# A change to a kernel

A Trainium2 kernel in Tile. Each change is traced through the code before it is run; then its result is given, and at the end why.

## The inputs

From the reference program:

~~~python
D_MODEL = 2048
BATCH = 1
SEQ = 256
DEPTH = 2
N_MIXERS = 2
N_RET_LAYERS = (DEPTH + 1) // 2
N_MLA_LAYERS = DEPTH // 2
RET_QK_DIM = 256
RET_HEADS = D_MODEL // RET_QK_DIM
RET_V_DIM = 2 * RET_QK_DIM
RET_QK = RET_HEADS * RET_QK_DIM
RET_VD = RET_HEADS * RET_V_DIM
RET_IN = 2 * RET_QK + 2 * RET_VD
RET_CHUNK = 128
MLA_NOPE = 128
MLA_ROPE = 64
MLA_V = 128
MLA_HEADS = D_MODEL // MLA_V
MLA_Q_LORA = D_MODEL // 4
MLA_KV_LORA = 512
MLA_IN = MLA_Q_LORA + MLA_KV_LORA + MLA_ROPE
MLA_Q_BLOCK = 128
D_FF = -(-8 * D_MODEL // (3 * 256)) * 256
ROPE_THETA = 10000.0
NORM_EPS = 1e-6
POS_OFFSET_MAX = 4096
kernel_name = "hybrid_retention_mla_swiglu_sandwich"
_drawn_inputs = setup_inputs
def setup_inputs(seed: int = 0) -> dict:
    key = jax.random.key(seed)
    ks = jax.random.split(key, 17)
    f32 = jnp.float32
    def w(k, shape, fan_in):
        return jax.random.normal(k, shape, f32) * (fan_in ** -0.5)
    def gain(k, shape):
        return 1.0 + 0.02 * jax.random.normal(k, shape, f32)
    x = jax.random.normal(ks[0], (BATCH, SEQ, D_MODEL), f32)
    positions = (jnp.arange(SEQ, dtype=jnp.int32)[None, :]
                 + jax.random.randint(ks[1], (BATCH, 1), 0, POS_OFFSET_MAX, dtype=jnp.int32))
    return {
        "x": x,
        "positions": positions,
        "norm_mix_pre": gain(ks[2], (DEPTH, D_MODEL)),
        "norm_mix_post": gain(ks[3], (DEPTH, D_MODEL)),
        "norm_ffn_pre": gain(ks[4], (DEPTH, D_MODEL)),
        "norm_ffn_post": gain(ks[5], (DEPTH, D_MODEL)),
        "ret_w_in": w(ks[6], (N_RET_LAYERS, D_MODEL, RET_IN), D_MODEL),
        "ret_gn_g": gain(ks[7], (N_RET_LAYERS, RET_VD)),
        "ret_w_out": w(ks[8], (N_RET_LAYERS, RET_VD, D_MODEL), RET_VD),
        "mla_w_in": w(ks[9], (N_MLA_LAYERS, D_MODEL, MLA_IN), D_MODEL),
        "mla_g_q": gain(ks[10], (N_MLA_LAYERS, MLA_Q_LORA)),
        "mla_g_kv": gain(ks[11], (N_MLA_LAYERS, MLA_KV_LORA)),
        "mla_w_uq": w(ks[12], (N_MLA_LAYERS, MLA_Q_LORA, MLA_HEADS * (MLA_NOPE + MLA_ROPE)), MLA_Q_LORA),
        "mla_w_ukv": w(ks[13], (N_MLA_LAYERS, MLA_KV_LORA, MLA_HEADS * (MLA_NOPE + MLA_V)), MLA_KV_LORA),
        "mla_w_out": w(ks[14], (N_MLA_LAYERS, MLA_HEADS * MLA_V, D_MODEL), MLA_HEADS * MLA_V),
        "ffn_w_gu": w(ks[15], (DEPTH, D_MODEL, 2 * D_FF), D_MODEL),
        "ffn_w_down": w(ks[16], (DEPTH, D_FF, D_MODEL), D_FF),
    }
def setup_inputs(seed=0):
    import zlib
    import numpy as np
    out = dict(_drawn_inputs(seed))
    spreads = {}
    factors = {'norm_ffn_post': 3.124, 'mla_g_q': 5.276, 'mla_g_kv': 3.812}
    for name, (base, spread) in spreads.items():
        noise = np.random.default_rng([zlib.crc32(name.encode()), seed]).standard_normal(out[name].shape)
        drawn = base * np.exp(spread * noise) if base else spread * noise
        out[name] = __import__('jax').numpy.asarray(drawn.astype(out[name].dtype))
    for name, factor in factors.items():
        out[name] = (out[name] * factor).astype(out[name].dtype)
    return out
~~~

## The kernel

This version passes the check below. Parts that the changes do not touch are left out, as marked.

~~~python
import math
from contextlib import ExitStack
import concourse.bass as bass
import concourse.tile as tile
from concourse import mybir
from concourse._compat import with_exitstack
F32 = mybir.dt.float32
F32R = mybir.dt.float32r
I32 = mybir.dt.int32
AF = mybir.ActivationFunctionType
ALU = mybir.AluOpType
PSUM = bass.MemoryType.PSUM
P = 128
SEQ = 256
D = 2048
DT = D // P
NT = SEQ // P
EPS = 1e-6
RH, RK, RV = 8, 256, 512
FF = 5632
AH, NOPE, ROPE, AV = 16, 128, 64, 128
QD = NOPE + ROPE
LORA = 512
NF_R, NF_M = RK // 2, ROPE // 2
NF = NF_R + NF_M
G_MIX, G_FFN, G_GN, G_Q, G_KV = 0, 32, 64, 96, 100
NG = 104
GU_SEVENS = (3, 4)
DN_SEVENS = (2, 5, 8, 11, 14, 17)
RTO_SEVENS = (2, 6, 10)
QK_SEVENS, VG_SEVENS = 2, 3
C_INV, C_ID, C_MASK, C_TWICE = 0, NF, NF + P, NF + 3 * P
C_DEC = C_TWICE + ROPE
NC = C_DEC + RH * 3 * P
MAGIC = 1.5 * 2.0**23
def _split_two_pi():
    parts, rest = [], 2.0 * math.pi
    for _ in range(3):
        unit = 2.0 ** (math.floor(math.log2(rest)) - 11)
        part = math.floor(rest / unit) * unit
        parts.append(part)
        rest -= part
    return parts
@with_exitstack
def trunk(
    ctx: ExitStack,
    tc: tile.TileContext,
    x: bass.AP,
    pos: bass.AP,
    gains: bass.AP,
    consts: bass.AP,
    g_mix_post: bass.AP,
    g_ffn_post: bass.AP,
    ret_qk: bass.AP,
    ret_vg: bass.AP,
    ret_out: bass.AP,
    mla_c: bass.AP,
    mla_kr: bass.AP,
    mla_up: bass.AP,
    mla_out: bass.AP,
    w_gu: bass.AP,
    w_down: bass.AP,
    out: bass.AP,
):
    nc = tc.nc
    nc.scalar.preload_act_table_set("silu_and_others")
    sb = ctx.enter_context(tc.tile_pool(name="sb", bufs=1))
    ps = ctx.enter_context(tc.tile_pool(name="ps", bufs=1, space=PSUM))
    def mm_bank(name):
        return ps.tile([P, 512], F32, tag="mm", bufs=6, name=name)
    def misc_bank(name):
        return ps.tile([P, 512], F32, tag="misc", bufs=2, name=name)
    junk = sb.tile([P, 512], mybir.dt.bfloat16, tag="junk", name="junk")
# ... lines 74 to 76 left out
    def use(n):
        for _ in range(n):
            nc.tensor.matmul(warm, idle[:, 0:P], idle, start=True, stop=True)
    use(7)
    xs = sb.tile([P, NT, D], F32, tag="xs", name="xs")
    cst = sb.tile([P, C_DEC], F32, tag="cst", name="cst")
    gcol = sb.tile([P, NG], F32, tag="gcol", name="gcol")
    pos_i = sb.tile([P, NT], I32, tag="posi", name="pos_i")
# ... lines 85 to 90 left out
    mhalf = sb.tile([P, 8], F32, tag="mhalf", name="mhalf")
    nc.vector.memset(mhalf, -0.5)
    def small(n, tag, bufs, name):
        return sb.tile([P, n], F32, tag=tag, bufs=bufs, name=name)
    def rsqrt(v, n, tag, bufs, name):
        r = small(n, tag, bufs, name)
        nc.gpsimd.tensor_tensor(out=r, in0=v, in1=mhalf[:, 0:n], op=ALU.pow)
        return r
    def squares(src, acc):
        n = src.shape[-1]
        nc.scalar.activation(out=junk[:, 0:n], in_=src, func=AF.Square, accum_out=acc)
    steps, order = [0], [0]
    todo = []
    def later(k, fn):
        order[0] += 1
        todo.append((steps[0] + k, order[0], fn))
    def step():
        steps[0] += 1
        while True:
            due = sorted(x for x in todo if x[0] < steps[0])
            if not due:
                return
            todo.remove(due[0])
            due[0][2]()
    cos_t = sb.tile([P, NT, NF], F32, tag="cos", name="cos_t")
    sin_t = sb.tile([P, NT, NF], F32, tag="sin", name="sin_t")
    def rotary_tables():
        with tc.tile_pool(name="rot", bufs=1) as rp:
            posf = rp.tile([P, NT], F32, name="posf")
            nc.vector.tensor_copy(out=posf, in_=pos_i)
            ang = rp.tile([P, NT, NF], F32, tag="rot", bufs=7, name="ang")
# ... lines 122 to 125 left out
            def rounded(src, scale, name):
                a = rp.tile([P, NT, NF], F32, tag="rot", bufs=7, name=f"{name}_a")
                nc.vector.tensor_scalar(
                    a, src, scalar1=scale, scalar2=MAGIC, op0=ALU.mult, op1=ALU.add
                )
                b = rp.tile([P, NT, NF], F32, tag="rot", bufs=7, name=f"{name}_b")
                nc.vector.tensor_scalar(b, a, scalar1=-MAGIC, scalar2=None, op0=ALU.add)
                return b
            k = rounded(ang, 1.0 / (2.0 * math.pi), "k")
            kh = rounded(k, 1.0 / 4096.0, "kh")
            kl = rp.tile([P, NT, NF], F32, tag="rot", bufs=7, name="kl")
# ... lines 137 to 140 left out
            for n, part in enumerate(_split_two_pi()):
                for m, (count, factor) in enumerate(((kh, 4096.0), (kl, 1.0))):
                    nxt = rp.tile([P, NT, NF], F32, tag="rot", bufs=7, name=f"r{n}{m}")
# ... lines 144 to 148 left out
            rc = rp.tile([P, NT, NF], F32, tag="rot", bufs=7, name="rc")
            nc.vector.tensor_scalar(rc, r, scalar1=lim, scalar2=-lim, op0=ALU.min, op1=ALU.max)
            ra = rp.tile([P, NT, NF], F32, tag="rot", bufs=7, name="ra")
            nc.vector.scalar_tensor_tensor(
                out=ra, in0=rc, scalar=-1.0, in1=rc, op0=ALU.mult, op1=ALU.max
            )
            rb = rp.tile([P, NT, NF], F32, tag="rot", bufs=7, name="rb")
# ... lines 156 to 160 left out
    tp7 = ctx.enter_context(tc.tile_pool(name="tp7", bufs=1))
    wp = ctx.enter_context(tc.tile_pool(name="wp", bufs=1))
    RAW, WB, MV = 4, 5, 6
    def split(hi, lo, src, g=None):
        if g is None:
            nc.scalar.copy(out=hi, in_=src)
            nc.vector.tensor_sub(out=lo, in0=src, in1=hi.bitcast(F32))
        else:
            nc.scalar.activation(out=hi, in_=src, func=AF.Copy, scale=g)
            nc.vector.scalar_tensor_tensor(
                out=lo, in0=src, scalar=g, in1=hi.bitcast(F32), op0=ALU.mult, op1=ALU.subtract
            )
    def weights(load, parts, name):
        raw = wp.tile([P, 1024], F32, tag="raw", bufs=RAW, name=f"{name}_raw")
        load(raw)
        hi = wp.tile([P, 1024], F32R, tag="whi", bufs=WB, name=f"{name}_hi")
        lo = wp.tile([P, 1024], F32R, tag="wlo", bufs=WB, name=f"{name}_lo")
        for a, n, g in parts:
            split(hi[:, a : a + n], lo[:, a : a + n], raw[:, a : a + n], g)
        return hi, lo, raw
    def gain(col, kt):
        return None if col is None else gcol[:, col + kt : col + kt + 1]
    def left_sums(a00, a01, a10, a11, sums, hi, lo):
        nc.vector.tensor_sub(out=sums[:, 0], in0=a10, in1=a11)
        nc.vector.tensor_sub(out=sums[:, 1], in0=sums[:, 0], in1=a00)
        nc.vector.tensor_sub(out=sums[:, 2], in0=a00, in1=a10)
        nc.vector.tensor_add(out=sums[:, 3], in0=sums[:, 1], in1=a01)
        split(hi, lo, sums)
    def right_sums(raw0, raw1, name):
# ... lines 190 to 192 left out
        ta = tp7.tile([P, 1024], F32, tag="tsum", bufs=2, name=f"{name}_ta")
        tb = tp7.tile([P, 1024], F32, tag="tsum", bufs=2, name=f"{name}_tb")
# ... lines 195 to 199 left out
        for both, src, n in ((ta, (1, 3), "a"), (tb, (2, 4), "b")):
            hi = wp.tile([P, 1024], F32R, tag="whi", bufs=WB, name=f"{name}_t{n}hi")
            lo = wp.tile([P, 1024], F32R, tag="wlo", bufs=WB, name=f"{name}_t{n}lo")
# ... lines 203 to 209 left out
    ):
        cols = [(0, 512), (512, 512)]
        if banks is None:
            banks = [[mm_bank(f"{name}_b{t}{c}") for c in range(2)] for t in range(NT)]
        else:
            cols = banks[1]
            banks = banks[0]
# ... lines 217 to 219 left out
        def product(bank, a, b):
            for i, j in ((0, 0), (0, 1), (1, 0)):
                plan.append(("mm", bank, lambda a=a, i=i: a()[i], lambda b=b, j=j: b()[j]))
        def run(t, kt, cs):
            for i, j in ((0, 0), (0, 1), (1, 0)):
                for c in cs:
                    a, n = cols[c]
                    plan.append((
                        "mm", (t, c), lambda kt=kt, c=c, i=i: lhs(kt, t, c)[i],
                        lambda kt=kt, a=a, n=n, j=j: w[kt][j][:, a : a + n],
                    ))
        def runs(t, some, by_bank):
            if by_bank:
                for c in range(2):
                    for kt in some:
                        run(t, kt, (c,))
                    if t == 1 and c == 0 and between is not None:
                        plan.append(("do", lambda: between(banks)))
            else:
                for kt in some:
                    run(t, kt, (0, 1))
        def load_one(kt):
            step()
            w[kt] = load(kt, True) if kt % 2 == 0 and kt // 2 in sevens else load(kt)
        def sums(p):
            w["t", p] = right_sums(w[2 * p][2], w[2 * p + 1][2], f"{name}_w{p}")
        def m_banks():
            for i, bank in ((1, mm_bank), (6, mm_bank), (5, misc_bank), (7, misc_bank)):
                ms[i] = bank(f"{name}_m{i}")
        def seven(p, final):
            k0, k1 = 2 * p, 2 * p + 1
            def b(kt, c):
                return lambda: tuple(x[:, c * 512 : (c + 1) * 512] for x in w[kt][:2])
# ... lines 253 to 258 left out
            }
            for i in (1, 6, 5, 7, 2, 3, 4) if final else (1, 2, 3, 5, 7, 6, 4):
                product(*m[i])
        parts = {}
        def combine():
            def kept(n):
                return wp.tile([P, 512], F32, tag="mv", bufs=MV, name=f"{name}_mv{n}")
            m1, u, v = kept(0), kept(1), kept(2)
            nc.scalar.copy(out=m1, in_=ms[1])
            nc.vector.tensor_add(out=u, in0=ms[6], in1=m1)
            nc.vector.tensor_add(out=v, in0=ms[7], in1=u)
            nc.vector.tensor_sub(out=u, in0=ms[5], in1=u)
            x = tp7.tile([P, 1024], F32, tag="tsum", bufs=2, name=f"{name}_mx")[:, 0:512]
            nc.vector.tensor_sub(out=x, in0=ms[5], in1=v)
            parts.update({(0, 0): m1, (0, 1): u, (1, 0): v, (1, 1): x})
        def add(t, c):
            src = parts[t, c]
            nc.vector.tensor_tensor(out=banks[t][c], in0=banks[t][c], in1=src, op=ALU.add)
        def adds(t):
            for c in range(2):
                plan.append(("add", (t, c), lambda c=c: add(t, c)))
        sevens = sorted(sevens)
        after = 2 * sevens[-1] + 2 if sevens else kts
        held = [[], []]
        for kt in range(kts):
# ... lines 284 to 304 left out
            pairs = after <= kt < after + 4 and kt % 2 == after % 2
            if last or lead <= kt + 1 < kts - max(skew - 1, 0) and not pairs:
                runs(1, held[1], last and skew > 1)
                held[1] = []
        carry_out(plan, banks, cols, ms)
        return banks
    def carry_out(plan, banks, cols, ms):
        begun, added = set(), {}
        ends = {}
        for n, e in enumerate(plan):
            if e[0] == "add":
                added[e[1]] = added.get(e[1], 0) + 1
            elif e[0] == "mm":
                ends[e[1], added.get(e[1], 0)] = n
        added = {}
        for n, e in enumerate(plan):
            if e[0] == "do":
                e[1]()
            elif e[0] == "add":
                e[2]()
                added[e[1]] = added.get(e[1], 0) + 1
            else:
                bank = e[1]
                out = banks[bank[0]][bank[1]][:, 0 : cols[bank[1]][1]] if isinstance(bank, tuple) else ms[bank]
                nc.tensor.matmul(
                    out, e[2](), e[3](), start=bank not in begun,
# ... lines 331 to 333 left out
    def first_sevens(lhs, kts, w, g, name, n, left):
# ... lines 335 to 337 left out
        plan = []
        raw1, t2, wt, last = {}, {}, {}, {}
        def mm(bank, a, b):
            for i, j in ((0, 0), (0, 1), (1, 0)):
                plan.append(("mm", bank, lambda i=i: a()[i], lambda j=j: b()[j]))
        def parts(nm):
            hi = wp.tile([P, 1024], F32R, tag="whi", bufs=WB, name=f"{name}_{nm}hi")
            lo = wp.tile([P, 1024], F32R, tag="wlo", bufs=WB, name=f"{name}_{nm}lo")
            return hi, lo
        def half(x, i):
            return tuple(y[:, i * 512 : (i + 1) * 512] for y in x)
        def begin(p):
            step()
            raw = wp.tile([P, 1024], F32, tag="raw", bufs=RAW, name=f"{name}_s0")
            nc.sync.dma_start(out=raw, in_=w[g, 2 * p])
            step()
            raw1[p] = r1 = sb.tile([P, 1024], F32, tag="y4", bufs=4, name=f"{name}_s1")
            nc.sync.dma_start(out=r1, in_=w[g, 2 * p + 1])
            b00, b01, b11 = raw[:, 0:512], raw[:, 512:1024], r1[:, 512:1024]
            ta = tp7.tile([P, 1024], F32, tag="tsum", bufs=2, name=f"{name}_ta")
            t2[p] = wp.tile([P, 512], F32, tag="mv", bufs=MV, name=f"{name}_t2")
            b, a = parts("b"), parts("a")
            nc.vector.tensor_add(out=ta[:, 0:512], in0=b00, in1=b01)
            nc.vector.tensor_add(out=t2[p], in0=ta[:, 0:512], in1=b11)
            split(*half(b, 0), b00)
            split(*half(b, 1), t2[p])
            nc.vector.tensor_add(out=ta[:, 512:1024], in0=b01, in1=b11)
            split(*a, ta)
            wt["b", p], wt["a", p] = b, a
        def rest(p):
            wt["c", p] = parts("c")
            split(*wt["c", p], raw1[p])
        def fourth(p):
            if p % 2 == 0:
                last[0] = parts("d")
            nc.vector.tensor_add(out=t2[p], in0=t2[p], in1=raw1[p][:, 0:512])
            wt["d", p] = half(last[0], p % 2)
            split(*wt["d", p], t2[p])
        kept = {}
        def copy_first():
            kept["m1"] = wp.tile([P, 512], F32, tag="mv", bufs=MV, name=f"{name}_mv0")
            nc.scalar.copy(out=kept["m1"], in_=banks[0][0])
        def sum_u():
            kept["u"] = wp.tile([P, 512], F32, tag="mv", bufs=MV, name=f"{name}_mv1")
            nc.vector.tensor_add(out=kept["u"], in0=banks[0][1], in1=kept["m1"])
        def sum_v():
            nc.vector.tensor_tensor(out=banks[1][0], in0=banks[1][0], in1=kept["u"], op=ALU.add)
            nc.scalar.copy(out=kept["m1"], in_=banks[1][0])
        def sum_c01():
            nc.vector.tensor_tensor(out=banks[0][1], in0=banks[1][1], in1=kept["u"], op=ALU.subtract)
        def sum_c11():
            nc.vector.tensor_tensor(out=banks[1][1], in0=banks[1][1], in1=kept["m1"], op=ALU.subtract)
        def s(p, i):
            return lambda: tuple(x[:, i] for x in left(p))
        for p in range(n):
            k0, k1 = 2 * p, 2 * p + 1
            plan.append(("do", lambda p=p: begin(p)))
            mm((0, 0), lambda k0=k0: lhs(k0, 0, 0), lambda p=p: half(wt["b", p], 0))
            if p == n - 1:
                plan.append(("add", (0, 0), copy_first))
            mm((0, 1), s(p, 1), lambda p=p: half(wt["b", p], 1))
            if p == n - 1:
                plan.append(("do", sum_u))
            mm((1, 0), s(p, 2), lambda p=p: half(wt["a", p], 1))
            if p == n - 1:
                plan.append(("add", (1, 0), sum_v))
            mm((1, 1), s(p, 0), lambda p=p: half(wt["a", p], 0))
        plan.append(("add", (0, 1), sum_c01))
        plan.append(("add", (1, 1), sum_c11))
        for p in range(n):
            plan.append(("do", lambda p=p: rest(p)))
            mm((0, 0), lambda p=p: lhs(2 * p + 1, 0, 0), lambda p=p: half(wt["c", p], 0))
        for p in range(n):
            mm((0, 1), s(p, 3), lambda p=p: half(wt["c", p], 1))
        for p in range(n):
            plan.append(("do", lambda p=p: fourth(p)))
            mm((1, 0), lambda p=p: lhs(2 * p + 1, 1, 0), lambda p=p: wt["d", p])
        tiles = {}
        def one(kt):
            step()
            tiles[kt] = load(kt)
        for kt in range(2 * n, kts):
            plan.append(("do", lambda kt=kt: one(kt)))
            for t in range(NT):
                for i, j in ((0, 0), (0, 1), (1, 0)):
                    for c in range(2):
                        plan.append((
                            "mm", (t, c), lambda kt=kt, t=t, c=c, i=i: lhs(kt, t, c)[i],
                            lambda kt=kt, c=c, j=j: tiles[kt][j][:, c * 512 : (c + 1) * 512],
                        ))
        carry_out(plan, banks, cols, {})
        return banks
    def tile_load(w, g, name, halves=0):
        def load(kt, first_half=False):
            n = 512 if kt < halves or first_half else 1024
            def dma(raw):
                for a in range(0, 1024, 512 if kt < halves else 1024):
                    m = 512 if kt < halves else 1024
                    nc.sync.dma_start(out=raw[:, a : a + m], in_=w[g, kt, :, a : a + m])
            parts = [(a, n, None) for a in range(0, 512 if first_half else 1024, n)]
            return weights(dma, parts, f"{name}_w{kt}")
        return load
    hp = ctx.enter_context(tc.tile_pool(name="hp", bufs=1))
    hT = hp.tile([P, DT, 2, NT, P], F32R, tag="hT", name="hT")
    PIECES = ((0, 2), (2, 2), (4, 4), (8, 4), (12, 4))
    watch = [None]
    def watched(pairs):
        made, held, tiles = {}, {}, [None]
        def seen(t, k0, n, part):
            for p in range(pairs):
                if k0 <= 2 * p < k0 + n:
                    held[t, p] = part[:, 2 * p - k0], part[:, 2 * p - k0 + 1]
                    if (1 - t, p) in held:
                        f, hi, lo = tiles[0](len(made))
                        left_sums(*held[0, p], *held[1, p], f, hi, lo)
                        made[p] = hi, lo
        watch[0] = seen
        return made, tiles
    def norm_piece(t, i, ssq, col):
        k0, n = PIECES[i]
        tp = misc_bank(f"htp{t}{i}")
        for j in range(n):
            nc.tensor.transpose(
                tp[:, j * P : (j + 1) * P], xs[:, t, (k0 + j) * P : (k0 + j + 1) * P], ident
            )
        ks = slice(k0, k0 + n)
        part = wp.tile([P, 512], F32, tag="mv", bufs=MV, name=f"hx{t}{i}")
        part = part[:, 0 : n * P].rearrange("p (j q) -> p j q", j=n)
        nc.vector.tensor_tensor(
            out=part, in0=tp[:, 0 : n * P].rearrange("p (j q) -> p j q", j=n),
            in1=gcol[:, col + k0 : col + k0 + n][:, :, None].to_broadcast([P, n, P]), op=ALU.mult,
        )
        split(hT[:, ks, 0, t, :], hT[:, ks, 1, t, :], part)
        if watch[0] is not None:
            watch[0](t, k0, n, part)
        later(1, lambda: squares(xs[:, t, k0 * P : (k0 + n) * P], ssq[:, i : i + 1]))
    def rms(ssq, n, tag, name):
        s = small(1, "s1", 4, f"{name}_s")
        nc.vector.tensor_reduce(out=s, in_=ssq, axis=mybir.AxisListType.X, op=ALU.add)
        v = small(1, "v1", 4, f"{name}_v")
        nc.vector.tensor_scalar(v, s, scalar1=1.0 / n, scalar2=EPS, op0=ALU.mult, op1=ALU.add)
        return rsqrt(v, 1, tag, 4, f"{name}_r")
    def h_lhs(kt, t, c):
        return hT[:, kt, 0, t, :], hT[:, kt, 1, t, :]
    rx_next = [None] * NT
    gu_next = [None]
    NEXT = ((1, 0, 2), (3, 1, 0), (3, 1, 1), (4, 1, 2), (5, 0, 3), (6, 1, 3), (8, 0, 4), (9, 1, 4))
    def next_input(make, ssq, name, col):
        def piece(t, i):
            make(t, i)
            norm_piece(t, i, ssq[t], col)
            if i == len(PIECES) - 1:
                later(2, lambda: rx_next.__setitem__(t, rms(ssq[t], D, "rx", f"{name}{t}")))
        return piece
    def closing(act, kts, w, g_post, col, name, gain_tile, skew=4, sevens=(), sums=None):
# ... lines 493 to 497 left out
        def parted(half, b):
            ah = wp.tile([P, 2, NT, P], F32R, tag="ah", bufs=3, name=f"{name}_ah")
            al = wp.tile([P, 2, NT, P], F32R, tag="al", bufs=3, name=f"{name}_al")
            a = act(2 * b, 2)
            split(ah, al, a)
            parts[half, b] = ah, al
            if b in sevens:
                f, hi, lo = sums()
                left_sums(a[:, 0, 0], a[:, 1, 0], a[:, 0, 1], a[:, 1, 1], f, hi, lo)
                parts["s", half, b] = hi, lo
        def update(t, k0, n):
            sl = slice(k0 * P, (k0 + n) * P)
            nc.vector.scalar_tensor_tensor(
                out=xs[:, t, sl], in0=yg[t, k0 // 8][:, k0 % 8 * P : (k0 % 8 + n) * P], scalar=r[t], in1=xs[:, t, sl],
                op0=ALU.mult, op1=ALU.add,
            )
        def finish(t):
            for c in range(4):
                sl = slice(c * 512, (c + 1) * 512)
                update(t, 4 * c, 4)
                nc.sync.dma_start(out=ov[:, t, sl], in_=xs[:, t, sl])
        if not last:
            nxt = [small(len(PIECES), "nxt", 4, f"{name}_nx{t}") for t in range(NT)]
            piece = next_input(lambda t, i: update(t, *PIECES[i]), nxt, f"{name}_x", col)
        parted(0, 0)
        for half in range(2):
            def lhs(kt, t, c):
                ah, al = parts[half, kt // 2]
                return ah[:, kt % 2, t, :], al[:, kt % 2, t, :]
            slices = tile_load(w, half, f"{name}{half}")
            def load(kt, *first_half):
                if kt == 8:
                    gp[0] = gain_tile(f"{name}_gp")
                    nc.sync.dma_start(
                        out=gp[0], in_=g_post[half * 1024 : (half + 1) * 1024].partition_broadcast(P)
                    )
                if kt % 2 == 0:
                    if kt + 2 < kts:
                        parted(half, kt // 2 + 1)
                    elif half == 0:
                        parted(1, 0)
                return slices(kt, *first_half)
            def stats(banks, t):
                for c in range(2):
                    col = half * 2 + c
                    squares(banks[t][c], ssq[t][:, col : col + 1])
                    if col == 2:
# ... lines 545 to 558 left out
            def scaled(banks, t):
                yg[t, half] = y = sb.tile([P, 1024], F32, tag="y4", bufs=4, name=f"{name}_y{t}")
                for c in range(2):
                    sl = slice(c * 512, (c + 1) * 512)
                    nc.vector.tensor_tensor(out=y[:, sl], in0=banks[t][c], in1=gp[0][:, sl], op=ALU.mult)
            def first_done(banks):
                stats(banks, 0)
                if last:
                    scaled(banks, 0)
                    finish(0)
                else:
                    piece(0, 0)
                    piece(0, 1)
                    scaled(banks, 0)
            banks = group(
                lhs, kts, load, f"{name}{half}", skew=skew if half else 0, tail=2 if half else 0,
                between=first_done if half else None, sevens=sevens,
                left=lambda p, half=half: parts["s", half, p],
            )
            if half:
                stats(banks, 1)
                scaled(banks, 1)
            else:
                for t in range(NT):
                    stats(banks, t)
                    scaled(banks, t)
        if last:
            finish(1)
        else:
            for k, t, i in NEXT:
                later(k, lambda t=t, i=i: piece(t, i))
    def retention():
        first = [small(len(PIECES), "nxt", 4, f"first{t}") for t in range(NT)]
        def load_x(c, t):
            nc.sync.dma_start(
                out=xs[:, t, c * 512 : (c + 1) * 512], in_=xv[:, t, c * 512 : (c + 1) * 512]
            )
        def load_constants():
            nc.sync.dma_start(out=pos_i, in_=pos)
            nc.sync.dma_start(out=cst[:, 0:C_ID], in_=consts[:, 0:C_ID])
            nc.sync.dma_start(out=cst[:, C_MASK:C_DEC], in_=consts[:, C_MASK:C_DEC])
        def tiles(n):
            f = wp.tile([P, 4, P], F32, tag="mv", bufs=MV, name="rxf")
            hi = wp.tile([P, 4, P], F32R, tag="ah", bufs=3, name="rxh")
            lo = wp.tile([P, 4, P], F32R, tag="al", bufs=3, name="rxl")
            return f, hi, lo
        ins, where = watched(max(QK_SEVENS, VG_SEVENS))
        where[0] = tiles
        load_x(0, 0)
        later(0, lambda: norm_piece(0, 0, first[0], G_MIX))
        later(0, lambda: norm_piece(0, 1, first[0], G_MIX))
        later(0, lambda: use(3))
        nc.sync.dma_start(out=gcol, in_=gains)
        for k, c, t in ((1, 0, 1), (2, 1, 0), (3, 1, 1), (5, 2, 0), (6, 2, 1), (8, 3, 0), (9, 3, 1)):
            later(k, lambda c=c, t=t: load_x(c, t))
        later(10, load_constants)
        for k, t, i in (
            (2, 1, 0), (2, 1, 1), (3, 0, 2), (3, 1, 2),
            (7, 0, 3), (7, 1, 3), (10, 0, 4), (10, 1, 4),
        ):
            later(k, lambda t=t, i=i: norm_piece(t, i, first[t], G_MIX))
        def qk_group(gq):
            name = f"rqk{gq}"
            if gq:
                return first_sevens(h_lhs, DT, ret_qk, gq, name, QK_SEVENS, lambda p: ins[p])
            return group(h_lhs, DT, tile_load(ret_qk, gq, name, 1), name, lead=3)
        def vg_group(h):
            return first_sevens(h_lhs, DT, ret_vg, h, f"rvg{h}", VG_SEVENS, lambda p: ins[p])
        with tc.tile_pool(name="rt_s", bufs=1) as sp:
            scores = {}
            def rotated(banks, rope_c, rope_s, rp):
                res = []
                for t in range(NT):
                    bc = rope_c[:, t, :][:, None, None, :].to_broadcast([P, 2, 2, NF_R])
                    bs = rope_s[:, t, :][:, None, None, :].to_broadcast([P, 2, 2, NF_R])
                    ab = []
                    for c in range(2):
                        v = banks[t][c].rearrange("p (h two f) -> p h two f", h=2, two=2)
                        a = rp.tile([P, 2, 2, NF_R], F32, tag="ra", bufs=2, name="rope_a")
                        b = rp.tile([P, 2, 2, NF_R], F32, tag="rb", bufs=2, name="rope_b")
                        nc.vector.tensor_tensor(out=a, in0=v, in1=bc, op=ALU.mult)
                        nc.vector.tensor_tensor(out=b, in0=v, in1=bs, op=ALU.mult)
                        ab.append((a, b))
                    for a, b in ab:
                        o = rp.tile([P, 2, 2, NF_R], F32, tag="ro", bufs=4, name="rope_o")
                        nc.vector.tensor_sub(out=o[:, :, 0, :], in0=a[:, :, 0, :], in1=b[:, :, 1, :])
                        nc.vector.tensor_add(out=o[:, :, 1, :], in0=b[:, :, 0, :], in1=a[:, :, 1, :])
                        res.append(o.rearrange("p h two f -> p (h two) f"))
                return res
            def head_scores(gq, rot, rp):
                dec = rp.tile([P, 2, 3 * P], F32, tag="dec", bufs=1, name=f"dec{gq}")
                nc.sync.dma_start(
                    out=dec,
                    in_=consts[:, C_DEC + gq * 6 * P : C_DEC + (gq + 1) * 6 * P].rearrange(
                        "p (h c) -> p h c", h=2
                    ),
                )
                qkT = rp.tile([P, 2, 4, NT, P], F32, tag="qkT", bufs=1, name=f"qkT{gq}")
                def transposes(t, c):
                    tp = misc_bank(f"rtp{gq}{t}{c}")
                    for j in range(4):
                        nc.tensor.transpose(tp[:, j * P : (j + 1) * P], rot[2 * t + c][:, j, :], ident)
                    nc.scalar.copy(
                        out=qkT[:, c, :, t, :], in_=tp.rearrange("p (j q) -> p j q", j=4)
                    )
                def products(h2):
# ... lines 665 to 672 left out
                    pr = sp.tile([P, 3 * P], F32, tag="pr", bufs=RH, name=f"pr{gq}{h2}")
# ... lines 674 to 682 left out
            with tc.tile_pool(name="rt_q", bufs=1) as rp:
                rope_c = rp.tile([P, NT, NF_R], F32, name="rope_c")
                rope_s = rp.tile([P, NT, NF_R], F32, name="rope_s")
# ... lines 686 to 698 left out
            with tc.tile_pool(name="rt_v", bufs=1) as rp:
                yT = rp.tile([P, RH * 4, NT, P], F32, name="yT")
                def mixed(h, t, pr, v, sg):
# ... lines 702 to 707 left out
                    for n, (left, right) in enumerate(terms):
                        nc.tensor.matmul(y, left, right, start=n == 0, stop=n == len(terms) - 1)
                    st = rp.tile([P, 6], F32, tag="bst", bufs=4, name="bst")
                    nc.vector.bn_stats(out=st, in_=y)
                    mv = rp.tile([P, 2], F32, tag="bmv", bufs=4, name="bmv")
                    nc.vector.bn_aggr(out=mv, in_=st)
                    ve = rp.tile([P, 1], F32, tag="bve", bufs=4, name="bve")
                    nc.vector.tensor_scalar(ve, mv[:, 1:2], scalar1=EPS, scalar2=None, op0=ALU.add)
                    rs = rsqrt(ve, 1, "grs", 4, "grs")
                    z = rp.tile([P, RV], F32, tag="z", bufs=2, name="z")
# ... lines 718 to 722 left out
                    def transposes():
                        tp = misc_bank(f"ztp{h}{t}")
                        for j in range(4):
                            nc.tensor.transpose(
                                tp[:, j * P : (j + 1) * P], z[:, j * P : (j + 1) * P], ident
                            )
                        for j in range(4):
                            nc.scalar.activation(
                                out=yT[:, h * 4 + j, t, :], in_=tp[:, j * P : (j + 1) * P], func=AF.Copy,
                                scale=gain(G_GN, h * 4 + j),
                            )
                    later(10, transposes)
                for h in range(RH):
                    if h:
                        banks = vg_group(h)
                    vh = rp.tile([P, NT, RV], F32R, tag="vh", bufs=1, name=f"vh{h}")
                    vl = rp.tile([P, NT, RV], F32R, tag="vl", bufs=1, name=f"vl{h}")
                    ph = rp.tile([P, 3 * P], F32R, tag="ph", bufs=1, name=f"ph{h}")
                    pl = rp.tile([P, 3 * P], F32R, tag="pl", bufs=1, name=f"pl{h}")
                    split(ph, pl, scores[h])
                    sg = rp.tile([P, NT, RV], F32, tag="sg", bufs=1, name=f"sg{h}")
                    for t in range(NT):
                        split(vh[:, t, :], vl[:, t, :], banks[t][0], rx[t])
                        nc.scalar.activation(
                            out=sg[:, t, :], in_=banks[t][1], func=AF.Silu, scale=rx[t]
                        )
                    for t in range(NT):
                        later(2 + t, lambda h=h, t=t, pr=(ph, pl), v=(vh, vl), sg=sg: mixed(h, t, pr, v, sg))
                def sums():
                    both = ("vh", "vl")[sums.n % 2]
                    sums.n += 1
                    s = rp.tile([P, 2, 4, P], F32R, tag=both, bufs=1, name="rs")
                    f = wp.tile([P, 4, P], F32, tag="mv", bufs=MV, name="rsf")
                    return f, s[:, 0], s[:, 1]
                sums.n = 0
                gu_next[0] = watched(max(GU_SEVENS))
                closing(
                    lambda k0, n: yT[:, k0 : k0 + n], RH * 4, ret_out, g_mix_post[0], G_FFN, "rto",
                    lambda name: rp.tile([P, 1024], F32, tag="sg", bufs=1, name=name), sevens=RTO_SEVENS, sums=sums,
                )
    def swiglu(i):
        with tc.tile_pool(name=f"ff{i}", bufs=1) as fp:
            aT = fp.tile([P, FF // P, NT, P], F32, name=f"aT{i}")
            def transposes(j, t, a):
                tp = misc_bank(f"ftp{i}{j}{t}")
                for b in range(4):
                    nc.tensor.transpose(tp[:, b * P : (b + 1) * P], a[:, b * P : (b + 1) * P], ident)
                nc.scalar.copy(
                    out=aT[:, j * 4 : j * 4 + 4, t, :], in_=tp.rearrange("p (j q) -> p j q", j=4)
                )
            def sums(n=0):
                f = wp.tile([P, 4, P], F32, tag="mv", bufs=MV, name=f"sf{i}")
                if n < 2:
                    hi = fp.tile([P, 4, P], F32R, tag="sa", bufs=4, name=f"sh{i}")
                    lo = fp.tile([P, 4, P], F32R, tag="sa", bufs=4, name=f"sl{i}")
                else:
                    hi = wp.tile([P, 4, P], F32R, tag="ah", bufs=3, name=f"sh{i}")
                    lo = wp.tile([P, 4, P], F32R, tag="al", bufs=3, name=f"sl{i}")
                return f, hi, lo
            ins, where = gu_next[0]
            where[0] = sums
            for j in range(FF // 512):
                name = f"gu{i}_{j}"
                if j:
                    banks = first_sevens(
                        h_lhs, DT, w_gu[i], j, name, GU_SEVENS[j % len(GU_SEVENS)], lambda p: ins[p]
                    )
                else:
                    banks = group(h_lhs, DT, tile_load(w_gu[i], j, name), name, lead=4)
                watch[0] = None
                both = fp.tile([P, NT, 512], F32, tag="fa", bufs=1, name="fa")
                for t in range(NT):
                    sg = fp.tile([P, 512], F32, tag="fsg", bufs=2, name="fsg")
                    nc.scalar.activation(out=sg, in_=banks[t][0], func=AF.Silu, scale=rx_next[t])
                    a = both[:, t, :]
                    nc.vector.scalar_tensor_tensor(
                        out=a, in0=banks[t][1], scalar=rx_next[t], in1=sg, op0=ALU.mult, op1=ALU.mult
                    )
                    later(2 + t, lambda j=j, t=t, a=a: transposes(j, t, a))
            closing(
                lambda k0, n: aT[:, k0 : k0 + n], FF // P, w_down[i], g_ffn_post[i],
                None if i else G_MIX + DT, f"dn{i}",
                lambda name: fp.tile([P, 1024], F32, tag="fa", bufs=1, name=name), sevens=DN_SEVENS, sums=sums,
            )
    def mla():
        with tc.tile_pool(name="ml", bufs=1) as mp:
            oT = mp.tile([P, AH, NT, P], F32, name="oT")
            c_hi = mp.tile([P, 8, NT, P], F32R, name="c_hi")
            c_lo = mp.tile([P, 8, NT, P], F32R, name="c_lo")
            krT = mp.tile([P, 2, NT, P], F32, name="krT")
            nc.vector.memset(krT, 0.0)
            scale = {}
            def rotate(pool, src, c, s, n, dst, name):
                bc = c[:, None, None, :].to_broadcast([P, n, 2, NF_M])
                bs = s[:, None, None, :].to_broadcast([P, n, 2, NF_M])
                a = pool.tile([P, n, 2, NF_M], F32, tag="ra", bufs=2, name=f"{name}a")
                b = pool.tile([P, n, 2, NF_M], F32, tag="rb", bufs=2, name=f"{name}b")
                nc.vector.tensor_tensor(out=a, in0=src, in1=bc, op=ALU.mult)
                nc.vector.tensor_tensor(out=b, in0=src, in1=bs, op=ALU.mult)
                nc.vector.tensor_sub(out=dst[:, :, 0, :], in0=a[:, :, 0, :], in1=b[:, :, 1, :])
                nc.vector.tensor_add(out=dst[:, :, 1, :], in0=b[:, :, 0, :], in1=a[:, :, 1, :])
            with tc.tile_pool(name="ml_c", bufs=1) as cp:
                kr_raw = cp.tile([P, DT, ROPE], F32, name="kr_raw")
                kr_w = cp.tile([P, DT, 2, ROPE], F32R, name="kr_w")
                krp = cp.tile([P, 2, NT, P], F32, name="krp")
                def kr_weights():
                    nc.sync.dma_start(out=kr_raw, in_=mla_kr)
                    for kt in range(DT):
                        split(
                            kr_w[:, kt, 0, :], kr_w[:, kt, 1, :], kr_raw[:, kt, :]
                        )
                later(10, kr_weights)
                cs = {}
                def kept(banks, t):
                    for c in range(2):
                        cv = cp.tile([P, LORA], F32, tag="cv", bufs=4, name=f"cv{t}{c}")
                        if c:
                            nc.vector.tensor_copy(out=cv, in_=banks[t][c])
                        else:
                            nc.scalar.copy(out=cv, in_=banks[t][c])
                        cs[t, c] = cv
                def latents(t, c):
                    tp = misc_bank(f"ctp{t}{c}")
                    for j in range(4):
                        nc.tensor.transpose(
                            tp[:, j * P : (j + 1) * P], cs[t, c][:, j * P : (j + 1) * P], ident
                        )
                    k4 = slice(4 * c, 4 * c + 4)
                    split(c_hi[:, k4, t, :], c_lo[:, k4, t, :], tp.rearrange("p (j q) -> p j q", j=4))
                def first_done(banks):
                    kept(banks, 0)
                    for c in range(2):
                        latents(0, c)
                banks = group(
                    h_lhs, DT, tile_load(mla_c, 0, "mc"), "mc", lead=4, skew=4, tail=2,
                    between=first_done,
                )
                kept(banks, 1)
                kr_bank = mm_bank("kr")
                for kt in range(DT):
                    nc.tensor.matmul(
                        kr_bank, kr_w[:, kt].rearrange("p a c -> p (a c)"),
                        hT[:, kt].rearrange("p a t q -> p (a t q)"), start=kt == 0, stop=kt == DT - 1,
                    )
                nc.scalar.copy(out=krp, in_=kr_bank.rearrange("p (a t q) -> p a t q", a=2, t=NT))
                for c in range(2):
                    later(2, lambda c=c: latents(1, c))
                for t in range(NT):
                    rx = rx_next[t]
                    sq = mp.tile([P, 2], F32, tag="csq", bufs=2, name=f"csq{t}")
                    for c in range(2):
                        squares(cs[t, c], sq[:, c : c + 1])
                    r2 = mp.tile([P, 1], F32, tag="r2", bufs=2, name="r2")
# ... lines 876 to 878 left out
                    v = mp.tile([P, 2], F32, tag="cvar", bufs=2, name="cvar")
                    nc.vector.tensor_scalar(v, sq, scalar1=r2, scalar2=EPS, op0=ALU.mult, op1=ALU.add)
                    rr = rsqrt(v, 2, "crs", 2, f"crs{t}")
                    s = mp.tile([P, 2], F32, tag="cscl", bufs=2, name=f"cscl{t}")
                    nc.vector.tensor_scalar(s, rr, scalar1=rx, scalar2=None, op0=ALU.mult)
                    sqs = mp.tile([P, 1], F32, tag="cqs", bufs=2, name=f"cqs{t}")
# ... lines 885 to 888 left out
                    for what, r in (("k", rx), ("q", sqs)):
                        for nm, src in (("c", cos_t), ("s", sin_t)):
                            tb = mp.tile([P, NF_M], F32, name=f"tab{what}{nm}{t}")
# ... lines 892 to 896 left out
                def rotary_key():
                    tp = misc_bank("krtp")
                    for t in range(NT):
# ... lines 900 to 904 left out
                        kr2 = cp.tile([P, 2, 2, NF_M], F32, tag="kr2", bufs=2, name=f"kr2{t}")
# ... lines 906 to 920 left out
                def pair_products(hp):
                    name = f"uq{hp}"
                    def load(kt):
                        def dma(raw):
                            nc.sync.dma_start(out=raw[:, 0 : 2 * QD + 512], in_=mla_up[hp, kt])
                        return weights(
                            dma, [(0, 2 * QD, gain(G_Q, kt)), (2 * QD, 512, gain(G_KV, kt))], f"{name}_w{kt}"
                        )
                    def lhs(kt, t, c):
                        return c_hi[:, c * 4 + kt, t, :], c_lo[:, c * 4 + kt, t, :]
                    qb = [[mm_bank(f"q{hp}{t}{c}") for c in range(2)] for t in range(NT)]
                    return group(
                        lhs, 4, load, name, lead=2 if hp else 4, banks=(qb, [(0, 2 * QD), (2 * QD, 512)])
                    )
                qb = pair_products(0)
            with tc.tile_pool(name="ml_a", bufs=1) as ap:
                def attention(hp, qb):
                    qkT = ap.tile([P, 4, NT, P], F32, tag="aqkT", bufs=1, name=f"aqkT{hp}")
                    qrT = ap.tile([P, NT, P], F32, tag="aqrT", bufs=1, name=f"aqrT{hp}")
                    kvs, qns = [], []
                    qr = ap.tile([P, NT, 2, 2, NF_M], F32, tag="qr", bufs=2, name="qr")
                    for t in range(NT):
                        sqs, skv, tabs = scale[t]
                        q4 = qb[t][0][:, 0 : 2 * QD].rearrange("p (h c) -> p h c", h=2)
                        qn = ap.tile([P, 2, NOPE], F32, tag="qn", bufs=2, name="qn")
# ... lines 946 to 950 left out
                        kv = ap.tile([P, 2, NOPE + AV], F32, tag=f"kv{t}", bufs=2, name=f"kv{t}")
# ... lines 952 to 956 left out
                    def transposes(t):
                        tp = misc_bank(f"atp{hp}{t}")
                        for h in range(2):
                            nc.tensor.transpose(tp[:, h * P : (h + 1) * P], qns[t][:, h, :], ident)
                        for h in range(2):
                            nc.tensor.transpose(
                                tp[:, (2 + h) * P : (3 + h) * P], kvs[t][:, h, 0:NOPE], ident
                            )
                        nc.vector.tensor_copy(
                            out=qkT[:, :, t, :], in_=tp.rearrange("p (j q) -> p j q", j=4)
                        )
                    def rotary():
                        tp = misc_bank(f"artp{hp}")
                        for t in range(NT):
                            nc.tensor.transpose(
                                tp[:, t * P : (t + 1) * P],
                                qr[:, t].rearrange("p h two f -> p (h two f)"), ident,
                            )
                        nc.scalar.copy(out=qrT, in_=tp[:, 0 : 2 * P].rearrange("p (t q) -> p t q", t=NT))
                    ps_ = {}
                    def scores(h):
# ... lines 978 to 989 left out
                        mx = ap.tile([P, 2], F32, tag="mx", bufs=4, name="mx")
                        sums = ap.tile([P, 2], F32, tag="sums", bufs=4, name="sums")
                        e = ap.tile([P, 3 * P], F32, tag="ex", bufs=2, name="ex")
                        for t, sl in ((1, slice(0, 2 * P)), (0, slice(2 * P, 3 * P))):
                            nc.vector.tensor_reduce(
                                out=mx[:, t : t + 1], in_=sc[:, sl], axis=mybir.AxisListType.X,
                                op=ALU.max, negate=True,
                            )
                            nc.scalar.activation(
# ... lines 999 to 1001 left out
                        ri = ap.tile([P, 2], F32, tag="ri", bufs=4, name="ri")
# ... lines 1003 to 1008 left out
                    def mixed(h):
# ... lines 1010 to 1012 left out
                                tp[:, b * P : (b + 1) * P], ps_[h][:, a * P : (a + 1) * P], ident
                            )
                        pT = ap.tile([P, 3 * P], F32, tag="pT", bufs=2, name="pT")
                        nc.vector.tensor_copy(out=pT, in_=tp[:, 0 : 3 * P])
                        def values():
                            o = misc_bank(f"ao{hp}{h}")
                            nc.tensor.matmul(
                                o[:, 0 : 2 * P], kvs[0][:, h, NOPE:], pT[:, 0 : 2 * P], start=True, stop=False
                            )
                            nc.tensor.matmul(
                                o[:, P : 2 * P], kvs[1][:, h, NOPE:], pT[:, 2 * P : 3 * P], start=False, stop=True
                            )
                            nc.scalar.copy(
                                out=oT[:, hp * 2 + h, :, :],
                                in_=o[:, 0 : 2 * P].rearrange("p (t q) -> p t q", t=2),
                            )
                        later(1, values)
                    later(1, lambda: transposes(0))
                    later(1, lambda: transposes(1))
                    later(1, rotary)
                    for h in range(2):
                        later(2 + h, lambda h=h: scores(h))
                        later(4 + h, lambda h=h: mixed(h))
                for hp in range(AH // 2):
                    if hp:
                        qb = pair_products(hp)
                    attention(hp, qb)
                gu_next[0] = watched(max(GU_SEVENS))
                closing(
                    lambda k0, n: oT[:, k0 : k0 + n], AH, mla_out, g_mix_post[1], G_FFN + DT, "mlo",
                    lambda name: ap.tile([P, 1024], F32, tag="aqkT", bufs=1, name=name),
                )
    retention()
    swiglu(0)
    mla()
    swiglu(1)
def _constants():
    import numpy as np
    inv = np.concatenate(
        [
            (10000.0 ** (-np.arange(0, d, 2, dtype=np.float64) / d)).astype(np.float32)
            for d in (RK, ROPE)
        ]
    )
    c = np.zeros((P, NC), np.float32)
    c[:, C_INV : C_INV + NF] = inv
    c[:, C_ID : C_ID + P] = np.eye(P)
    c[:, C_TWICE : C_TWICE + ROPE] = np.tile(np.eye(ROPE), (2, 1))
    i = np.arange(P)
    diag = np.where(i[None, :] <= i[:, None], 0.0, -1e30)
    c[:, C_MASK : C_MASK + P] = diag
    c[:, C_MASK + P : C_MASK + 2 * P] = diag
    rel = i[None, :] - i[:, None]
    for h in range(RH):
        lg = float(np.log1p(-np.exp2(np.float32(-5.0 - h))))
        inner = np.where(rel >= 0, np.exp(lg * np.maximum(rel, 0)), 0.0)
        across = np.exp(lg * (rel + P))
        c[:, C_DEC + h * 3 * P : C_DEC + (h + 1) * 3 * P] = (
# ... lines 1071 to 1073 left out
def kernel(**inputs):
# ... lines 1075 to 1087 left out
    def sliced(w, n):
        k = w.shape[0] // P
        return np.ascontiguousarray(w.reshape(k, P, -1, n).transpose(2, 0, 1, 3))
    def paired(w):
        k = w.shape[0] // P
        w = w.reshape(k, P, 2, -1, 512).transpose(3, 0, 1, 2, 4)
        return np.ascontiguousarray(w).reshape(-1, k, P, 1024)
    arrays = {
# ... lines 1096 to 1101 left out
        "ret_qk": paired(a["ret_w_in"][0][:, : 2 * D]),
        "ret_vg": paired(a["ret_w_in"][0][:, 2 * D :]),
        "ret_out": sliced(a["ret_w_out"][0], 1024),
        "mla_c": sliced(a["mla_w_in"][0][:, : 2 * LORA], 1024),
        "mla_kr": np.ascontiguousarray(
            a["mla_w_in"][0][:, 2 * LORA :].reshape(DT, P, ROPE).transpose(1, 0, 2)
        ),
        "mla_up": np.concatenate(
            [sliced(a["mla_w_uq"][0], 2 * QD), sliced(a["mla_w_ukv"][0], 512)], axis=-1
        ),
        "mla_out": sliced(a["mla_w_out"][0], 1024),
        "w_gu": np.stack([paired(w) for w in a["ffn_w_gu"]]),
        "w_down": np.stack([sliced(w, 1024) for w in a["ffn_w_down"]]),
    }
# ... lines 1116 to 1118 left out
    args = [
        nc.dram_tensor(n, v.shape, mybir.dt.from_np(v.dtype), kind="ExternalInput").ap()
        for n, v in arrays.items()
    ]
    o = nc.dram_tensor("out", (SEQ, D), F32, kind="ExternalOutput").ap()
# ... lines 1124 to 1128 left out
~~~

## The check

Each version is built for the chip and then run in the instruction-level simulator with its race detector on. The run must end, and the outputs must be finite and agree with the reference within bounds. A version can fail by a data race, a semaphore race, a deadlock, NaN or inf, wrong values, a read of memory that it has not written, or a refusal by the build. The simulator fills memory that was never written with NaN and refuses most reads of bytes that still belong to an earlier tile. Tile gives a tile its slot at its first write; tiles of one tag take their slots in the order in which the code first writes them, while other ready work may be reordered; a deadlock over slots is found when the kernel is built.

## Change 1, to the kernel above

~~~diff
--- before.py
+++ after.py
@@ -25,10 +25,10 @@
 NF = NF_R + NF_M
 G_MIX, G_FFN, G_GN, G_Q, G_KV = 0, 32, 64, 96, 100
 NG = 104
-GU_SEVENS = (3, 4)
+GU_SEVENS = 4
 DN_SEVENS = (2, 5, 8, 11, 14, 17)
 RTO_SEVENS = (2, 6, 10)
-QK_SEVENS, VG_SEVENS = 2, 3
+QK_SEVENS, VG_SEVENS = 3, (3, 4)
 C_INV, C_ID, C_MASK, C_TWICE = 0, NF, NF + P, NF + 3 * P
 C_DEC = C_TWICE + ROPE
 NC = C_DEC + RH * 3 * P
@@ -401,7 +401,9 @@
             mm((1, 0), s(p, 2), lambda p=p: half(wt["a", p], 1))
             if p == n - 1:
                 plan.append(("add", (1, 0), sum_v))
-            mm((1, 1), s(p, 0), lambda p=p: half(wt["a", p], 0))
+            for q in (range(p - 1, p + 1) if p == n - 1 else range(p - 1, p)):
+                if q >= 0:
+                    mm((1, 1), s(q, 0), lambda q=q: half(wt["a", q], 0))
         plan.append(("add", (0, 1), sum_c01))
         plan.append(("add", (1, 1), sum_c11))
         for p in range(n):
@@ -602,7 +604,7 @@
             hi = wp.tile([P, 4, P], F32R, tag="ah", bufs=3, name="rxh")
             lo = wp.tile([P, 4, P], F32R, tag="al", bufs=3, name="rxl")
             return f, hi, lo
-        ins, where = watched(max(QK_SEVENS, VG_SEVENS))
+        ins, where = watched(max(QK_SEVENS, *VG_SEVENS))
         where[0] = tiles
         load_x(0, 0)
         later(0, lambda: norm_piece(0, 0, first[0], G_MIX))
@@ -623,7 +625,7 @@
                 return first_sevens(h_lhs, DT, ret_qk, gq, name, QK_SEVENS, lambda p: ins[p])
             return group(h_lhs, DT, tile_load(ret_qk, gq, name, 1), name, lead=3)
         def vg_group(h):
-            return first_sevens(h_lhs, DT, ret_vg, h, f"rvg{h}", VG_SEVENS, lambda p: ins[p])
+            return first_sevens(h_lhs, DT, ret_vg, h, f"rvg{h}", VG_SEVENS[h % 2], lambda p: ins[p])
         with tc.tile_pool(name="rt_s", bufs=1) as sp:
             scores = {}
             def rotated(banks, rope_c, rope_s, rp):
@@ -755,7 +757,7 @@
                     f = wp.tile([P, 4, P], F32, tag="mv", bufs=MV, name="rsf")
                     return f, s[:, 0], s[:, 1]
                 sums.n = 0
-                gu_next[0] = watched(max(GU_SEVENS))
+                gu_next[0] = watched(GU_SEVENS)
                 closing(
                     lambda k0, n: yT[:, k0 : k0 + n], RH * 4, ret_out, g_mix_post[0], G_FFN, "rto",
                     lambda name: rp.tile([P, 1024], F32, tag="sg", bufs=1, name=name), sevens=RTO_SEVENS, sums=sums,
@@ -785,7 +787,7 @@
                 name = f"gu{i}_{j}"
                 if j:
                     banks = first_sevens(
-                        h_lhs, DT, w_gu[i], j, name, GU_SEVENS[j % len(GU_SEVENS)], lambda p: ins[p]
+                        h_lhs, DT, w_gu[i], j, name, GU_SEVENS, lambda p: ins[p],
                     )
                 else:
                     banks = group(h_lhs, DT, tile_load(w_gu[i], j, name), name, lead=4)
@@ -1037,7 +1039,7 @@
                     if hp:
                         qb = pair_products(hp)
                     attention(hp, qb)
-                gu_next[0] = watched(max(GU_SEVENS))
+                gu_next[0] = watched(GU_SEVENS)
                 closing(
                     lambda k0, n: oT[:, k0 : k0 + n], AH, mla_out, g_mix_post[1], G_FFN + DT, "mlo",
                     lambda name: ap.tile([P, 1024], F32, tag="aqkT", bufs=1, name=name),
~~~

### Trace

1. Hunks in diff order.
 - Constants: `GU_SEVENS` turns from `(3, 4)` into `4`. `QK_SEVENS` goes from 2 to 3, `VG_SEVENS` from 3 to `(3, 4)`.
 - `first_sevens`: the plan entries of bank (1,1) are moved one pair later; they read `left(q)` index 0 and `wt["a", q]` (tags `whi`, `wlo`).
 - `retention`: `watched(max(QK_SEVENS, *VG_SEVENS))` sets how many pairs of left sums are made; `tiles` gives them slots of `mv`, `ah`, `al`.
 - `vg_group`: the count is now `VG_SEVENS[h % 2]`.
 - Two calls become `watched(GU_SEVENS)`, and the `swiglu` call passes `GU_SEVENS` directly.

2. Are the constants used consistently? `max(GU_SEVENS)` would fail on an int, but both printed uses become `watched(GU_SEVENS)`, and `GU_SEVENS[j % len(GU_SEVENS)]` is replaced. `max(3, *(3, 4))` is 4. `range(pairs)` in `watched` receives 4 in all three places. No name or type error appears in printed lines.

3. Does the delayed (1,1) plan list every product once, after its operand exists?
 - n=4. p=0: `range(-1, 0)` gives q=-1, skipped by `if q >= 0`. p=1: q=0. p=2: q=1. p=3: `range(2, 4)` gives q=2 and 3.
 - n=3. p=0: none. p=1: q=0. p=2: q=1 and 2.
 - `wt["a", q]` is set in `begin(q)`, whose "do" entry stands earlier in the plan. The lambdas bind `q=q`, and `s(q, 0)` binds its argument at the call. `sum_c11` is appended after the loop. Each pair is multiplied exactly once, before bank (1,1) is read.

4. Does the delay hold a `whi` slot too long? WB is 5, and the order of first writes is b0, a0, b1, a1, b2, a2, b3, a3, then c0 to c3, then d.
 - b2 is the fifth tile. a2 takes b0's slot; b0 is read by p=0's (0,0) and (0,1) products.
 - For b3, a0's last read is now in p=1's entries, before `begin(3)`.
 - For a3, b1 was read in p=1. For c0, a1's last read is in p=2. For c1, c2 and c3, b2, a2 and b3 are all last read by the end of p=3.
 - The first d takes a3's slot, read at the end of the first loop. The second d (p=2) takes c0's slot, read by the (0,0) and (0,1) products that precede `fourth`.
 Every reused tile has its last reader earlier in the plan, so the rotation holds.

5. Do the other per-pair tags of `first_sevens` fit n=4? `y4` has 4 slots for `raw1[0..3]`. `mv` has 6: `t2[0..3]` plus `kept["m1"]` and `kept["u"]`, exactly 6. `t2[p]` is last used in `fourth(p)`, and the kept tiles are last used in `sum_c11` and `sum_c01`. No seventh `mv` tile is written inside those printed lines. The next group's tiles come after these readers.

6. How many left-sum tiles does `swiglu` hold? In its `sums(n)`, n=0 and n=1 take `hi` and `lo` from `sa` (2 pairs × 2 tiles = 4 slots, `bufs=4`). n=2 and n=3 take one `ah` and one `al` each, 2 of 3 slots. Four pairs fit there. One `ah`/`al` slot remains, but `parted` in the second `closing` comes after the last gate/up group, when the sums have no later reader except the `dn` plan's own sums.

7. How many does `retention` hold? Its `tiles(n)` ignores `n`:
 `hi = wp.tile([P, 4, P], F32R, tag="ah", bufs=3, name="rxh")`
 `lo = wp.tile([P, 4, P], F32R, tag="al", bufs=3, name="rxl")`
 `seen` calls `tiles[0](len(made))` once for each pair p below `pairs`, as soon as both row tiles are held.
 - Piece 0 (k0=0, n=2): p=0; made at t=1, first `ah` and `al`.
 - Piece 1 (k0=2, n=2): p=1; second slots.
 - Piece 2 (k0=4, n=4): `4 <= 2p < 8` gives p=2 and p=3. Earlier `pairs` was 3, so only p=2 passed; now p=3 passes as well. At (3,1,2) both are made: p=2 fills the third slot, p=3 asks for a fourth of `bufs=3`.

8. Can the fourth pair wait for a slot to become free? `ins[0]`, `ins[1]` and `ins[2]` are read by `first_sevens` in the qk group and in every vg group through `lambda p: ins[p]`. The printed loop calls `vg_group(h)` for h=1 to 7, with n=4 at h=1, 3, 5, 7 and n=3 at h=2, 4, 6. So each of the first three tiles has its last reader in vg 7: `s(p, 3)` for `ins[p]` in the (0,1) products. A slot is released only after all accessors of its tile, hence not before vg 7.

9. Can vg 7 be reached while pair 3 is unwritten? vg 1 has n=4 and reads `ins[3]` at p=3: `mm((0, 1), s(p, 1), ...)`, `mm((1, 0), s(p, 2), ...)`, `mm((1, 1), ...)` and `s(3, 3)`. Those products need the `split(hi, lo, sums)` that is `ins[3]`'s first write. vg 7's `ins[0]` products need weight tiles and banks of rotating tags (`whi`, `wlo`; presumably `mm_bank`, whose allocation in `first_sevens` is in left-out lines 335 to 337) that follow vg 1's in order. The `whi` tag alone suffices: vg 7's b0 is written after vg 1's tiles are released, and those are released only after vg 1's products with `ins[3]`.
 The circle is: write of `ins[3]` → release of an `ah` slot → vg 7's reads → vg 1's products → write of `ins[3]`.

10. Could reordering avoid it? First writes inside one tag keep code order, so no later `ah` tile can pass, and the readers of the first three pairs are fixed by the plan. Even within vg 7 alone, n=4 needs four pairs readable while the tag has three slots; vg 7's (0,1) products with `s(p, 3)` for p=0, 1, 2 come after its p=3 products with `ins[3]` in the same accumulating banks. No schedule satisfies this. The left-out lines of `first_sevens` cannot add a slot to `ah` or `al`, whose `bufs=3` is printed at each use.

11. Weighing. The delayed products, the five-slot weight rotation and the `swiglu` counts all close. The four pairs of left sums in `retention` against three slots of `ah` and `al` do not. It stops the slot allocation itself, on every schedule, before any value could be computed. The forecast is that the build finds a deadlock over the `ah`/`al` slots.

Verdict before the run: it deadlocks (chance of passing: 3 in 100).

### Result

The version deadlocked.

~~~text
DeadlockException: Deadlock detected!
Tile rxh_246 (needed by I-252, InstTensorCopy from kernel.py::166) is waiting for a slot of tag 'ah' of pool 'wp' (bufs=3); all of that tag's slots are held by rxh_161, rxh_177, rxh_237.
Tile ph2_3038 (needed by I-3040, InstTensorCopy from kernel.py::166) is waiting for a slot of tag 'ph' of pool 'rt_v' (bufs=1); all of that tag's slots are held by ph1_2637.
Tile rvg1_w12_raw_2545 (needed by I-2546, InstDMACopy from kernel.py::438) is waiting for a slot of tag 'raw' of pool 'wp' (bufs=4); all of that tag's slots are held by rvg1_w10_raw_2509, rvg1_w11_raw_2527, rvg1_w8_raw_2473, rvg1_w9_raw_2491.
Tile rvg1_chi_2426 (needed by I-2428, InstTensorCopy from kernel.py::166) is waiting for a slot of tag 'whi' of pool 'wp' (bufs=5); all of that tag's slots are held by rvg1_ahi_2371, rvg1_bhi_2369, rvg1_chi_2405, rvg1_chi_2412, rvg1_chi_2419.
Tile rvg3_s1_3055 (needed by I-3056, InstDMACopy from kernel.py::355) is waiting for a slot of tag 'y4' of pool 'sb' (bufs=4); all of that tag's slots are held by rvg1_s1_2365, rvg2_s1_2654, rvg2_s1_2715, rvg2_s1_2746.
If the tiles on a line above must be live at the same time, raise bufs= for their tag or give some of them another tag.
  line 1126, in kernel: with tile.TileContext(nc) as tc:
~~~

## Trying a fix

Steps 7 to 9 found it: `rxh_246` is the fourth pair's `hi`; `rxh_161`, `rxh_177` and `rxh_237` are the first three, filling `ah`. The waits on `ph`, `raw`, `whi` and `y4` follow from it. Pair 3 needs storage outside `ah` and `al`.

~~~diff
--- before.py
+++ after.py
@@ -602,6 +602,10 @@
         def tiles(n):
             f = wp.tile([P, 4, P], F32, tag="mv", bufs=MV, name="rxf")
-            hi = wp.tile([P, 4, P], F32R, tag="ah", bufs=3, name="rxh")
-            lo = wp.tile([P, 4, P], F32R, tag="al", bufs=3, name="rxl")
+            if n < 3:
+                hi = wp.tile([P, 4, P], F32R, tag="ah", bufs=3, name="rxh")
+                lo = wp.tile([P, 4, P], F32R, tag="al", bufs=3, name="rxl")
+            else:
+                s = tp7.tile([P, 2, 4, P], F32R, tag="tsum", bufs=2, name="rxs")
+                hi, lo = s[:, 0], s[:, 1]
             return f, hi, lo
         ins, where = watched(max(QK_SEVENS, *VG_SEVENS))
~~~

A `tsum` slot holds 1024 four-byte elements, exactly both parts of pair 3, so SBUF does not grow. The other slot serves `ta`, whose readers precede the next `ta`. `right_sums` needs both slots only in `closing`, after the last reader in vg 7. Remaining risks are a `tsum` user in left-out lines, the F32R tile in an F32 tag, and the value bounds with more sevens. These look small against the closed slot count. Chance of passing: 86 in 100.

The patched version passed the check.

The run confirms that pair 3 fits one `tsum` slot until vg 7 and that the four-pair vg groups stay within the bounds; the patched version was not run on a chip. The patch cures the fault and keeps the whole change. It leaves `ta` one slot of `tsum` from pair 3's first write until the last read of `ins[3]` in vg 7; the `rto` closing has both slots again. "Pair 3 needs storage outside `ah` and `al`" is too strong: the message also offers a larger `bufs=`.

## Why change 1 failed

The deciding rule, that a tile waits until a slot of its tag is free, comes from the message and the check's text. Before the change `max(2, 3)` made three pairs in `retention`, one for each slot of `ah` and `al`, and no vg group read an `ins[3]`. That count, not anything in `first_sevens`, protected these lines.

On a chip. The build stops while the instructions are being ordered, so no program exists and nothing reaches a chip.

The trace in hindsight. The forecast was right, and steps 7 to 9 decided it.

Step 6 is right that `parted` in the `dn` closing comes after the last gate/up group. It leaves out that `parted` also serves the `rto` and `mlo` closings, whose `ah` tiles come before the watched sums in the code. It is loose in "except the `dn` plan's own sums": those are new tiles, not readers of the watched sums. Step 10 holds: the `s(p, 3)` products add to bank (0,1) after `sum_c01` has written it, and `sum_c01` reads bank (1,1) with its p=3 products, so that order is a data dependence.

Step 9's bank allocation rested on left-out lines, as it said; `whi` carried the argument. It is loose where it says of vg 1's `whi` tiles that they are released only after the products with `ins[3]`: the message lists only one b, one a and three c tiles as still held, so b0 to a2 had been released. Those that wait are b3 and a3, read with `ins[3]` itself, and the c tiles, whose `s(p, 3)` products follow `sum_c01`. They close the circle, because c3 finds no slot and every later `whi` tile must follow it. The patched version bears out steps 3 to 6 together: the delay, the rotation with four pairs and the four gate/up pairs pass.

To carry over. When a change raises how many precomputed tiles are kept for later groups, count them against `bufs` of the tag in each function that allocates them, since one allocator here had a second tag (`sa`) for its first two pairs and the other did not.
